# Transformer block with differential and top-k sparse attention and gated FFN

A Trainium2 kernel in Tile, and a series of changes to it. Each change is traced through the code, then its result is given.

The kernel processes 1024 rows in eight tiles of 128 and keeps most matmul operands as a high and a low part, mostly multiplied in the three passes of `PASS`. A first phase normalises and transposes the input, projects queries, keys, values and gates to DRAM scratch, and interleaves index logits and top-256 selection on VectorE through the generators behind `pump`. The attention phase walks 96 `Unit` objects as a software pipeline: each step traces the stages of `u.f` at their lags, and rotating `pm0`, `ms`, `pT` and PSUM slots carry data between TensorE, VectorE and ScalarE. The stored queries are negated, so the masks add `BIG` and the softmax takes a minimum. Gated branch outputs then feed the output projection, the second norm, the FFN and the final norm; tracked tile accesses and slot releases order all of it.

## The inputs

The reference program's inputs, by name, type and shape:

~~~text
x: float32 [1, 1024, 1024]
positions: int32 [1, 1024]
norm_mix_g: float32 [1, 1024]
w_in: float32 [1, 1024, 5416]
idx_k_norm_g: float32 [1, 32]
idx_k_norm_b: float32 [1, 32]
diff_lambda_q1: float32 [1, 64]
diff_lambda_k1: float32 [1, 64]
diff_lambda_q2: float32 [1, 64]
diff_lambda_k2: float32 [1, 64]
diff_subln_g: float32 [1, 128]
gate_b: float32 [1, 2048]
w_branch_dsa: float32 [1, 512, 1024]
w_branch_diff: float32 [1, 512, 1024]
w_out: float32 [1, 1024, 1024]
norm_ffn_g: float32 [1, 1024]
w_ffn_in: float32 [1, 1024, 5632]
w_ffn_out: float32 [1, 2816, 1024]
norm_final_g: float32 [1024]
~~~

## The kernel

This version passes the check below.

~~~python
import math
from contextlib import ExitStack
import concourse.bass as bass
import concourse.tile as tile
from concourse import mybir
from concourse._compat import with_exitstack
F32 = mybir.dt.float32
F32R = mybir.dt.float32r
BF = mybir.dt.bfloat16
I32 = mybir.dt.int32
AF = mybir.ActivationFunctionType
OP = mybir.AluOpType
AX = mybir.AxisListType
PSUM = bass.MemoryType.PSUM
DRAM = bass.MemoryType.DRAM
P = 128
S = 1024
D = 1024
NT = S // P
KC = D // P
F = 2816
NF = F // P
N_TOP = 256
LAM_INIT = 0.8 - 0.6 * math.exp(-0.3 * 0)
EPS = 1e-6
SUB_EPS = 1e-5
BIG = 1e30
FILL = -3.4028235e38
GONE = -3.3e38
FREQ = [1.0, 0.1939227432012558, 0.03760603070259094, 0.007292664609849453,
        0.0014142135623842478, 0.00027424818836152554, 5.3182957344688475e-05,
        1.0313385246263351e-05]
def _pi_parts():
    v, parts = 2.0 * math.pi, []
    for _ in range(4):
        e = math.floor(math.log2(v)) - 7
        p = math.floor(v / 2.0 ** e) * 2.0 ** e
        parts.append(p)
        v -= p
    return parts
@with_exitstack
def block_kernel(ctx, tc, x, pos, g_mix, w_qk, w_v, q_scale, w_idx, w_gate, ikg, ikb, lams, sub_g, gate_b,
                 w_bdsa, w_bdiff, w_out, g_ffn, w_ffi, w_ffo, g_fin, out):
    nc = tc.nc
    V, A, G, T = nc.vector, nc.scalar, nc.gpsimd, nc.tensor
    const = ctx.enter_context(tc.tile_pool(name="const", bufs=1))
    dram = ctx.enter_context(tc.tile_pool(name="scratch", bufs=1, space=DRAM))
    ps = ctx.enter_context(tc.tile_pool(name="ps", bufs=2, space=PSUM))
    small = ctx.enter_context(tc.tile_pool(name="small", bufs=10))
    def mm_bank():
        return ps.tile([P, 512], F32, name="mm")
    def tr_bank():
        return ps.tile([P, 4, P], F32, name="tr")
    def big_bank():
        return ps.tile([P, 2, 512], F32, name="big")
    ident = const.tile([P, P], F32, name="ident")
    caus = const.tile([P, P], F32, name="caus")
    zero = const.tile([P, P], F32, name="zero")
    G.memset(zero, 0.0)
    G.memset(ident, 1.0)
    G.affine_select(ident, ident, pattern=[[-1, P]], compare_op=OP.is_equal, fill=0.0, base=0,
                    channel_multiplier=1)
    G.affine_select(caus, zero, pattern=[[-1, P]], compare_op=OP.is_ge, fill=BIG, base=0,
                    channel_multiplier=1)
    def column(src, n, name):
        t = const.tile([P, n], F32, name=name)
        nc.sync.dma_start(t, src)
        return t
    def row(src, n, name, pool=const):
        t = pool.tile([P, n], F32, name=name, bufs=1)
        nc.sync.dma_start(t, bass.AP(tensor=src.tensor, offset=src.offset, ap=[[0, P], [1, n]]))
        return t
    nhalf = const.tile([P, NT], F32, name="nhalf")
    G.memset(nhalf, -0.5)
    def rsqrt(dst, ssq, n, eps):
        k = ssq.shape[-1]
        v = small.tile([P, NT], F32, name="rs_v")
        V.tensor_scalar(v[:, :k], ssq, 1.0 / n, eps, op0=OP.mult, op1=OP.add)
        G.tensor_tensor(dst, v[:, :k], nhalf[:, :k], op=OP.pow)
    def split(hi, lo, src, lo_eng):
        A.activation(hi, src, AF.Copy)
        lo_eng.tensor_sub(lo, src, hi.bitcast(F32))
    qk_hi = [dram.tile([64, 16, S], F32, name=f"qkh{g}") for g in range(2)]
    qk_lo = [dram.tile([64, 16, S], F32, name=f"qkl{g}") for g in range(2)]
    v_dr = [dram.tile([NT, P, 512], F32, name=f"vdr{g}") for g in range(2)]
    gate_dr = [dram.tile([P, S], F32, name=f"gdr{c}") for c in range(16)]
    mb_dr = [dram.tile([P, S], F32, name=f"mbdr{c}") for c in range(KC)]
    PASS = ((0, 0), (1, 0), (0, 1))
    class Weights:
        def __init__(self, pool, raw, n, tag=""):
            self.pool, self.raw, self.n, self.tag = pool, raw, n, tag
        def get(self, src, lo_eng=G, tag="", n=None):
            w = src.shape[-1]
            raw = self.pool.tile([P, 1024], F32, name="raw", bufs=self.raw)
            nc.sync.dma_start(raw[:, :w], src)
            hi = self.pool.tile([P, 1024], F32R, name="whi" + tag, bufs=n or self.n)
            lo = self.pool.tile([P, 1024], F32R, name="wlo" + tag, bufs=n or self.n)
            split(hi[:, :w], lo[:, :w], raw[:, :w], lo_eng)
            return hi, lo
    def norm(pool, xt, grow, **kw):
        h = pool.tile([P, D], F32, **(kw or {"name": "h"}))
        sq = small.tile([P, 1], F32, name="ssq")
        A.activation(h, xt, AF.Square, accum_out=sq)
        r = small.tile([P, 1], F32, name="rstd")
        rsqrt(r, sq, D, EPS)
        V.scalar_tensor_tensor(h, xt, r, grow, op0=OP.mult, op1=OP.mult)
        return h
    def to_T(h, hi, lo):
        for q in range(2):
            pt = tr_bank()
            for j in range(4):
                k = q * 4 + j
                T.transpose(pt[:, j, :], h[:, k * P:(k + 1) * P], ident)
            split(hi[:, q * 4:q * 4 + 4, :], lo[:, q * 4:q * 4 + 4, :], pt, V)
    def halves(i):
        ext = (i + 1) * P
        return (1, ext) if ext <= 512 else (2, ext // 2)
    ph = ExitStack()
    bs = ExitStack()
    bp = bs.enter_context(tc.tile_pool(name="bias", bufs=1, side="right"))
    bias = [bp.tile([P, (i + 1) * P], BF, name=f"bias{i}") for i in range(NT)]
    for i in range(2):
        if i:
            G.memset(bias[i][:, :i * P], 0.0)
        V.tensor_copy(bias[i][:, i * P:], caus)
    hp = ph.enter_context(tc.tile_pool(name="hT", bufs=1))
    hT = [hp.tile([P, KC, S], F32R, name="hT_hi"), hp.tile([P, KC, S], F32R, name="hT_lo")]
    kst_p = ph.enter_context(tc.tile_pool(name="work", bufs=1))
    work = {i: kst_p.tile([P, (i + 1) * P], F32, name=f"score{i}") for i in range(2, NT)}
    wp1 = ph.enter_context(tc.tile_pool(name="w1", bufs=1))
    W = Weights(wp1, 2, 4)
    def rope(eng, pool, xv, tabs, half, **kw):
        x1, x2 = xv[..., 0:half], xv[..., half:2 * half]
        shp = list(x1.shape)
        a = pool.tile([shp[0], 2] + shp[1:], F32, name="rope_a", **kw)
        b = pool.tile([shp[0], 2] + shp[1:], F32, name="rope_b", **kw)
        eng.tensor_mul(a[:, 0], x1, tabs[0])
        eng.tensor_mul(a[:, 1], x2, tabs[1])
        eng.tensor_mul(b[:, 0], x2, tabs[2])
        eng.tensor_mul(b[:, 1], x1, tabs[3])
        eng.tensor_add(x1, a[:, 0], b[:, 0])
        eng.tensor_add(x2, a[:, 1], b[:, 1])
    late = ExitStack()
    ip = late.enter_context(tc.tile_pool(name="idx", bufs=2))
    kst = ip.tile([P, S], F32R, name="kst", bufs=1)
    IX = ip.tile([P, NT, 296], F32, name="ix", bufs=1)
    def idx_proj(t):
        pt = mm_bank()
        n = 0
        for k in range(KC):
            for a, b in PASS:
                T.matmul(pt[:, :296], lhsT=hT[a][:, k, t * P:(t + 1) * P],
                         rhs=wi[k // 2][b][:, (k % 2) * 296:(k % 2) * 296 + 296],
                         start=n == 0, stop=n == 23)
                n += 1
        A.activation(IX[:, t, :], pt[:, :296], AF.Copy)
    def idx_keys(rp):
        kx = IX[:, :, 256:288]
        bc = [P, NT, 32]
        mu = small.tile([P, NT], F32, name="mu")
        V.tensor_reduce(mu, kx, axis=AX.X, op=OP.add)
        V.tensor_scalar(mu, mu, 1.0 / 32, None, op0=OP.mult)
        V.tensor_sub(kx, kx, mu[:, :, None].to_broadcast(bc))
        kj = sp.tile([P, 512], F32, name="xx", bufs=4)[:, :256].rearrange("p (t d) -> p t d", t=NT)
        V.tensor_mul(kj, kx, kx)
        kvar = small.tile([P, NT], F32, name="kvar")
        V.tensor_reduce(kvar, kj, axis=AX.X, op=OP.add)
        kr = small.tile([P, NT], F32, name="krs")
        rsqrt(kr, kvar, 32, EPS)
        V.tensor_mul(kx, kx, kr[:, :, None].to_broadcast(bc))
        V.tensor_mul(kx, kx, kg[:, None, :].to_broadcast(bc))
        V.tensor_add(kx, kx, kb[:, None, :].to_broadcast(bc))
        tabs = [tb[:, :, j:j + 1, :].to_broadcast([P, NT, 9, 4]) for tb in (csI, snI) for j in range(2)]
        rope(V, rp, IX[:, :, 0:288].rearrange("p t (m d) -> p t m d", d=32), tabs, 4)
        V.tensor_scalar(IX[:, :, 288:296], IX[:, :, 288:296], 1.0 / 16, None, op0=OP.mult)
    def idx_kT(g):
        k4 = ip.tile([P, 4, 4, 32], F32, name="q4", bufs=1)
        A.activation(k4, IX[:, 4 * g:4 * g + 4, None, 256:288].to_broadcast([P, 4, 4, 32]), AF.Copy)
        tr = tr_bank()
        for j in range(4):
            T.transpose(tr[:, j, :], k4[:, j].rearrange("p a b -> p (a b)"), ident)
        ksl = kst[:, g * 512:(g + 1) * 512]
        tf = tr.rearrange("p a b -> p (a b)")
        A.activation(ksl, tf, AF.Copy)
        for q0 in (32, 96):
            V.tensor_sub(ksl[q0:q0 + 32], tf[q0:q0 + 32], ksl[q0:q0 + 32].bitcast(F32))
    ready = {"t": 1}
    def idx_q(t, g, qst):
        q4 = ip.tile([P, 4, 4, 32], F32, name="q4", bufs=1)
        A.activation(q4, IX[:, t, g * P:(g + 1) * P].rearrange("p (h d) -> p h d", h=4)
                     [:, :, None, :].to_broadcast([P, 4, 4, 32]), AF.Copy)
        tr = tr_bank()
        for j in range(4):
            T.transpose(tr[:, j, :], q4[:, j].rearrange("p a b -> p (a b)"), ident)
        A.activation(qst[:, 4 * g:4 * g + 4, :], tr, AF.Copy)
        V.tensor_sub(qst[64:128, 4 * g:4 * g + 4, :], tr[64:128],
                     qst[64:128, 4 * g:4 * g + 4, :].bitcast(F32))
    def logits_gen():
        nq = None
        for t in range(2, NT):
            ext = (t + 1) * P
            ix = IX[:, t, :]
            if nq is None:
                nq = ip.tile([P, 8, P], F32R, name="qst")
                idx_q(t, 0, nq)
                idx_q(t, 1, nq)
            qst = nq
            nh, w = halves(t)
            for h in range(8):
                lg = big_bank()
                for u in range(nh):
                    T.matmul(lg[:, u, :w], lhsT=qst[:, h, :], rhs=kst[:, u * w:(u + 1) * w],
                             start=True, stop=True)
                rl = ip.tile([P, S], F32, name="rl")
                rv = rl[:, :ext]
                A.activation(rv.rearrange("p (u w) -> p u w", u=nh), lg[:, :nh, :w], AF.Relu)
                wh = ix[:, 288 + h:289 + h]
                if h == 0:
                    V.tensor_scalar(work[t], rv, wh, None, op0=OP.mult)
                else:
                    V.scalar_tensor_tensor(work[t], rv, wh, work[t], op0=OP.mult, op1=OP.add)
                if h in (3, 5) and t + 1 < NT:
                    if h == 3:
                        nq = ip.tile([P, 8, P], F32R, name="qst")
                    idx_q(t + 1, (h - 3) // 2, nq)
                if h == 7:
                    G.affine_select(work[t][:, t * P:], work[t][:, t * P:], pattern=[[-1, P]],
                                    compare_op=OP.is_ge, fill=FILL, base=0, channel_multiplier=1)
                    ready["t"] = t
                yield ext * 1.3e-3 + 0.06
    def topk_gen():
        for t in range(2, NT):
            while ready["t"] < t:
                yield None
            ext = (t + 1) * P
            for _ in range(N_TOP // 8):
                m8 = small.tile([P, 8], F32, name="m8")
                V.max(m8, work[t])
                V.match_replace(work[t], m8, work[t], GONE)
                yield ext * 2.35e-3
            V.tensor_scalar(bias[t], work[t], GONE, BIG, op0=OP.not_equal, op1=OP.mult)
            yield ext * 1.2e-3
    lg_it, tk_it = logits_gen(), topk_gen()
    debt = {"us": 0.0}
    def pump(us, lg):
        debt["us"] += us
        for _ in range(lg):
            c = next(lg_it, None)
            if c is None:
                break
            debt["us"] -= c
        while debt["us"] > 0:
            c = next(tk_it, None)
            if c is None:
                debt["us"] = 0.0
                break
            debt["us"] -= c
    with tc.tile_pool(name="xin", bufs=2) as xp:
        xts = {}
        def load_x(i):
            xts[i] = xp.tile([P, D], F32, name="xt")
            nc.sync.dma_start(xts[i], x[i * P:(i + 1) * P, :])
        load_x(0)
        grow = row(g_mix, D, "grow", xp)
        load_x(1)
        hs = {0: norm(xp, xts[0], grow)}
        wi = [W.get(w_idx[j], V if j % 2 else G) for j in range(4)]
        for i in range(NT + 1):
            if i + 2 < NT:
                load_x(i + 2)
            if i + 1 < NT:
                hs[i + 1] = norm(xp, xts[i + 1], grow)
            if i < NT:
                to_T(hs.pop(i), hT[0][:, :, i * P:(i + 1) * P], hT[1][:, :, i * P:(i + 1) * P])
            if 0 <= i - 1 < NT:
                idx_proj(i - 1)
        posi = const.tile([P, NT], I32, name="posi")
        nc.sync.dma_start(posi, pos)
        gb = column(gate_b, 16, "gb")
        sg = column(sub_g, 1, "sg")
        V.tensor_scalar(sg, sg, 1.0 - LAM_INIT, None, op0=OP.mult)
        qs = column(q_scale, 1, "qs")
        kg = row(ikg, 32, "kg")
        kb = row(ikb, 32, "kb")
        lam_t = row(lams, 256, "lam_t")
    posf = const.tile([P, NT], F32, name="posf")
    V.tensor_copy(posf, posi)
    sp = late.enter_context(tc.tile_pool(name="stage", bufs=2))
    tabT = [sp.tile([P, S], F32, name=f"tab{j}", bufs=1) for j in range(2)]
    csI = const.tile([P, NT, 2, 4], F32, name="csI")
    snI = const.tile([P, NT, 2, 4], F32, name="snI")
    MAGIC = 1.5 * 2.0 ** 23
    with tc.tile_pool(name="rope", bufs=1, side="right") as rp:
        ang = rp.tile([P, NT, 8], F32, name="ang")
        kk = rp.tile([P, NT, 8], F32, name="kk")
        kh = rp.tile([P, NT, 8], F32, name="kh")
        sn = rp.tile([P, NT, 8], F32, name="sn")
        cs = rp.tile([P, NT, 8], F32, name="cs")
        for f in range(8):
            V.tensor_scalar(ang[:, :, f], posf, FREQ[f], None, op0=OP.mult)
        V.tensor_scalar(kk, ang, 1.0 / (2.0 * math.pi), None, op0=OP.mult)
        V.tensor_scalar(kk, kk, MAGIC, None, op0=OP.add)
        V.tensor_scalar(kk, kk, -MAGIC, None, op0=OP.add)
        V.tensor_scalar(kh, kk, 4096.0 * MAGIC, None, op0=OP.add)
        V.tensor_scalar(kh, kh, -4096.0 * MAGIC, None, op0=OP.add)
        V.tensor_sub(kk, kk, kh)
        for c in _pi_parts():
            V.scalar_tensor_tensor(ang, kh, -c, ang, op0=OP.mult, op1=OP.add)
            V.scalar_tensor_tensor(ang, kk, -c, ang, op0=OP.mult, op1=OP.add)
        V.tensor_scalar(ang, ang, 3.1415925, -3.1415925, op0=OP.min, op1=OP.max)
        A.activation(sn, ang, AF.Sin)
        A.activation(cs, ang, AF.Abs)
        V.tensor_scalar(cs, cs, -1.0, math.pi / 2, op0=OP.mult, op1=OP.add)
        A.activation(cs, cs, AF.Sin)
        for j in range(2):
            V.tensor_copy(csI[:, :, j, :], cs[:, :, 0:8:2])
            V.tensor_scalar(snI[:, :, j, :], sn[:, :, 0:8:2], 2.0 * j - 1.0, None, op0=OP.mult)
        for j, src in enumerate((cs, sn)):
            for g in range(2):
                wide = sp.tile([P, 512], F32, name="xx", bufs=4).rearrange("p (t a b) -> p t a b", t=4, a=8)
                V.tensor_copy(wide, src[:, 4 * g:4 * g + 4, :, None].to_broadcast([P, 4, 8, 16]))
                tr = tr_bank()
                for i in range(4):
                    T.transpose(tr[:, i, :], wide[:, i].rearrange("p a b -> p (a b)"), ident)
                A.activation(tabT[j][:, g * 512:(g + 1) * 512], tr.rearrange("p a b -> p (a b)"), AF.Copy)
        idx_keys(rp)
    nlam = const.tile([P, 1], F32, name="nlam")
    lsc = const.tile([P, 2, 64], F32, name="lsc")
    lsm = const.tile([P, 2], F32, name="lsm")
    lv = lam_t.rearrange("p (a b c) -> p a b c", a=2, b=2)
    V.tensor_mul(lsc, lv[:, :, 0, :], lv[:, :, 1, :])
    V.tensor_reduce(lsm, lsc, axis=AX.X, op=OP.add)
    A.activation(lsm, lsm, AF.Exp)
    V.tensor_sub(nlam, lsm[:, 1:2], lsm[:, 0:1])
    V.tensor_scalar(nlam, nlam, -LAM_INIT, None, op0=OP.add)
    srcs = []
    for br in range(2):
        srcs += [w_qk[br, c] for c in range(8)]
    srcs += [w_v[g, j] for g in range(4) for j in range(2)] + [w_gate[c] for c in range(16)]
    wt = {}
    def fetch(n):
        if n < len(srcs) and n not in wt:
            wt[n] = W.get(srcs[n])
    def chunk_mm(dst, w, u):
        n = 0
        for k in range(KC):
            for a, b in PASS:
                T.matmul(dst, lhsT=w[b][:, k * P:(k + 1) * P], rhs=hT[a][:, k, u * 512:(u + 1) * 512],
                         start=n == 0, stop=n == 23)
                n += 1
    def store(br, c, u, hi, lo):
        for t, dr in ((hi, qk_hi), (lo, qk_lo)):
            nc.sync.dma_start(dr[br].rearrange("d m s -> (d m) s")[c * P:(c + 1) * P, u * 512:(u + 1) * 512],
                              t.bitcast(F32))
    def st_tiles():
        return sp.tile([P, 512], F32R, name="st_hi", bufs=3), sp.tile([P, 512], F32R, name="st_lo", bufs=3)
    fetch(0)
    fetch(1)
    extra = [lambda: idx_kT(0), lambda: idx_kT(1)]
    def fill(us):
        if extra:
            extra.pop(0)()
        else:
            pump(us, 2)
    for br in range(2):
        w0 = 8 * br
        for u in range(2):
            fetch(w0 + 2 + u)
            xx = []
            for c in range(2):
                pt = mm_bank()
                chunk_mm(pt, wt[w0 + c], u)
                xx.append(sp.tile([P, 512], F32, name="xx", bufs=4))
                A.activation(xx[c], pt, AF.Copy, scale=qs[:, 0:1])
                fill(4.4)
            ct, st = (tb[:, u * 512:(u + 1) * 512] for tb in tabT)
            ra = sp.tile([P, 512], F32, name="ra", bufs=1)
            rb = sp.tile([P, 512], F32, name="rb", bufs=1)
            G.tensor_mul(ra, xx[0], ct)
            G.tensor_mul(rb, xx[1], st)
            G.tensor_sub(ra, ra, rb)
            G.tensor_mul(xx[1], xx[1], ct)
            G.tensor_mul(xx[0], xx[0], st)
            G.tensor_add(xx[1], xx[1], xx[0])
            for c, o in enumerate((ra, xx[1])):
                hi, lo = st_tiles()
                split(hi, lo, o, V)
                store(br, c, u, hi, lo)
        for c in range(2, 8):
            fetch(w0 + c + 2)
            for u in range(2):
                pt = mm_bank()
                chunk_mm(pt, wt[w0 + c], u)
                hi, lo = st_tiles()
                A.activation(hi, pt, AF.Copy, scale=qs[:, 0:1])
                V.scalar_tensor_tensor(lo, pt, qs[:, 0:1], hi.bitcast(F32), op0=OP.mult, op1=OP.subtract)
                store(br, c, u, hi, lo)
                fill(4.4)
    for g in range(4):
        w0 = 16 + 2 * g
        for s in range(4):
            if s % 2 == 0:
                fetch(w0 + 2 + s // 2)
            pt = mm_bank().rearrange("p (a b) -> p a b", a=2)
            for tt in range(2):
                t = 2 * s + tt
                n = 0
                for k in range(KC):
                    for a, b in PASS:
                        T.matmul(pt[:, tt, :], lhsT=hT[a][:, k, t * P:(t + 1) * P],
                                 rhs=wt[w0 + k // 4][b][:, (k % 4) * 256:(k % 4) * 256 + 256],
                                 start=n == 0, stop=n == 23)
                        n += 1
            xe = sp.tile([P, 512], F32, name="xx", bufs=4).rearrange("p (a b) -> p a b", a=2)
            A.activation(xe, pt, AF.Copy)
            nc.sync.dma_start(v_dr[g // 2][2 * s:2 * s + 2].rearrange("c p d -> p c d")
                              [:, :, g % 2 * 256:(g % 2 + 1) * 256], xe)
            fill(5.0)
    pump(0.0, 100)
    late.close()
    sp = ph.enter_context(tc.tile_pool(name="gst", bufs=2))
    stk = bs.enter_context(tc.tile_pool(name="stk", bufs=4, side="right"))
    causw = stk.tile([P, S], BF, name="causw", bufs=1)
    G.memset(causw[:, :S - P], 0.0)
    V.tensor_copy(causw[:, S - P:], caus)
    def load_map(br, m):
        q = stk.tile([P, S], F32R, name="qs")
        kh_ = stk.tile([P, S], F32R, name="khs")
        kl_ = stk.tile([P, S], F32R, name="kls")
        for j in range(2):
            rows = slice(j * 64, j * 64 + 64)
            nc.sync.dma_start(q[rows].bitcast(F32), (qk_lo if j else qk_hi)[br][:, m, :])
            nc.sync.dma_start(kh_[rows].bitcast(F32), qk_hi[br][:, 8 + m, :])
            nc.sync.dma_start(kl_[rows].bitcast(F32), qk_lo[br][:, 8 + m, :])
        return q, kh_, kl_
    def load_v(br, pr):
        v = stk.tile([P, NT, P], F32, name="vt", bufs=2)
        nc.sync.dma_start(v, v_dr[br].rearrange("c p d -> p c d")[:, :, pr * P:(pr + 1) * P])
        return v
    maps, vals = {}, {}
    def load_head(br, h):
        if (br, h) in vals or h >= 4:
            return
        for m in range(2):
            maps[br, 2 * h + m] = load_map(br, 2 * h + m)
        vals[br, h] = load_v(br, h)
    load_head(0, 0)
    for c in range(16):
        fetch(24 + c + 2)
        gt = big_bank()
        for u in range(2):
            chunk_mm(gt[:, u, :], wt[24 + c], u)
        ge = sp.tile([P, S], F32, name="ge")
        A.activation(ge, gt.rearrange("p a b -> p (a b)"), AF.Sigmoid, bias=gb[:, c:c + 1])
        nc.sync.dma_start(gate_dr[c], ge)
        if c == 15:
            A.activation(small.tile([P, 1], F32, name="warm"), ge[:, 0:1], AF.Exp)
        pump(10.2, 0)
    pump(1000.0, 0)
    ph.close()
    at = ExitStack()
    W2 = Weights(at.enter_context(tc.tile_pool(name="w2", bufs=1)), 2, 4)
    op_ = at.enter_context(tc.tile_pool(name="oT", bufs=1))
    oT = [op_.tile([P, 4, S], F32R, name="oT_hi"), op_.tile([P, 4, S], F32R, name="oT_lo")]
    at1 = ExitStack()
    ap_ = at1.enter_context(tc.tile_pool(name="att", bufs=2))
    SP, WL = 1, 1
    PR = {'diff_A0': 20, 'diff_A1': 20}
    BO = 1
    LB, LC, LD, NP = 2, 3, 7, 3
    NM = 3
    ORDER = (7, 0, 6, 1, 5, 2, 4, 3)
    def scores(mp, t):
        q, kh_, kl_ = mp
        nh, w = halves(t)
        n = max(w, 256)
        sp_ = big_bank()
        for u in range(nh):
            for j, kk_ in enumerate((kh_, kl_)):
                T.matmul(sp_[:, u, :n], lhsT=q[:, t * P:(t + 1) * P], rhs=kk_[:, u * w:u * w + n],
                         start=j == 0, stop=j == 1)
        return sp_[:, :nh, :w], nh
    def transposed(pm, t, on_act):
        at_ = ap_.tile([P, NT, P], F32, name="pT", bufs=2)
        for c0 in range(0, t + 1, 4):
            n = min(4, t + 1 - c0)
            tr = tr_bank()
            for c in range(n):
                T.transpose(tr[:, c, :], pm[:, (c0 + c) * P:(c0 + c + 1) * P], ident)
            if c0 in on_act:
                A.activation(at_[:, c0:c0 + n, :], tr[:, :n, :], AF.Copy)
            else:
                V.tensor_copy(at_[:, c0:c0 + n, :], tr[:, :n, :])
        return at_
    def pv(at_, t, v, sl_=slice(0, P)):
        o = mm_bank()
        for c in range(t + 1):
            T.matmul(o[:, sl_], lhsT=at_[:, c, :], rhs=v[:, c, sl_], start=c == 0, stop=c == t)
        return o
    def finish_T(o_rows, chunk, scale):
        for half in range(2):
            tr = tr_bank()
            for j in range(4):
                T.transpose(tr[:, j, :], o_rows[:, half * 4 + j, :], ident)
            tf = tr.rearrange("p a b -> p (a b)")
            hi, lo = (o[:, chunk, half * 512:half * 512 + 512] for o in oT)
            if scale is None:
                split(hi, lo, tf, V)
            else:
                A.activation(hi, tf, AF.Copy, scale=scale)
                V.scalar_tensor_tensor(lo, tf, scale, hi.bitcast(F32), op0=OP.mult, op1=OP.subtract)
    def branch(wb, c):
        bt = big_bank()
        n = 0
        for k in range(4):
            for a, b in PASS:
                for u in range(2):
                    T.matmul(bt[:, u, :], lhsT=wb[k][b][:, c * P:(c + 1) * P],
                             rhs=oT[a][:, k, u * 512:(u + 1) * 512], start=n == 0, stop=n == 11)
                n += 1
        return bt.rearrange("p a b -> p (a b)")
    class Unit:
        pass
    rows_of = {}
    def rows_tile(key):
        if key not in rows_of:
            rows_of[key] = ap_.tile([P, NT, P], F32, name="oh")
        return rows_of[key]
    def diff_Q(u, m):
        sv, nh = scores(maps[0, 2 * u.h + m], u.t)
        ms = ap_.tile([P, S], F32, name="ms", bufs=NM)
        mx = small.tile([P, 1], F32, name="mx")
        V.tensor_tensor_reduce(ms[:, :u.ext].rearrange("p (u w) -> p u w", u=nh), sv,
                               causw[:, S - u.ext:].rearrange("p (u w) -> p u w", u=nh), 1.0,
                               -FILL, OP.add, OP.min, accum_out=mx)
        pm = ap_.tile([P, S], F32, name=f"pm{m}", bufs=2 if m else NP)
        sm = small.tile([P, 1], F32, name="sm")
        A.activation(pm[:, :u.ext], ms[:, :u.ext], AF.Exp, bias=mx, scale=-1.0, accum_out=sm)
        u.pm.append(pm)
        u.sm.append(sm)
    def diff_A0(u):
        u.pm, u.sm = [], []
        diff_Q(u, 0)
    def diff_A1(u):
        diff_Q(u, 1)
    def diff_X(u):
        u.rc = small.tile([P, 1], F32, name="rc")
        V.reciprocal(u.rc, u.sm[0])
        cf = small.tile([P, 1], F32, name="cf")
        V.reciprocal(cf, u.sm[1])
        V.scalar_tensor_tensor(cf, u.sm[0], nlam, cf, op0=OP.mult, op1=OP.mult)
        p0, p1 = u.pm[0][:, :u.ext], u.pm[1][:, :u.ext]
        V.scalar_tensor_tensor(p0, p1, cf, p0, op0=OP.mult, op1=OP.add)
    def diff_B(u):
        u.pT = transposed(u.pm[0], u.t, (0, 4))
    def diff_C(u):
        o = pv(u.pT, u.t, vals[0, u.h])
        ob = rows_tile((0, u.h))
        A.activation(ob[:, u.t, :], o[:, :P], AF.Copy, scale=u.rc)
        if u.last:
            jk = ap_.tile([P, S], F32, name="gt").rearrange("p (a b) -> p a b", a=NT)
            G.tensor_mul(jk, ob, ob)
            ssq = small.tile([P, NT], F32, name="ssq8")
            V.tensor_reduce(ssq, jk, axis=AX.X, op=OP.add)
            rs = small.tile([P, NT], F32, name="rs8")
            rsqrt(rs, ssq, P, SUB_EPS)
            G.tensor_mul(ob, ob, rs[:, :, None].to_broadcast([P, NT, P]))
    def diff_D(u):
        if u.last:
            finish_T(rows_of.pop((0, u.h)), u.h, sg[:, 0:1])
            if u.h == 2:
                u.wb.extend(W2.get(w_bdiff[k]) for k in range(4))
    def dsa_A(u):
        sv, nh = scores(maps[1, u.m], u.t)
        ms = ap_.tile([P, S], F32, name="ms", bufs=NM)
        msv = ms[:, :u.ext].rearrange("p (u w) -> p u w", u=nh)
        mx = small.tile([P, 1], F32, name="mx")
        V.tensor_tensor_reduce(msv, sv, bias[u.t].rearrange("p (u w) -> p u w", u=nh), 1.0,
                               -FILL, OP.add, OP.min, accum_out=mx)
        u.pm = ap_.tile([P, S], F32, name="pm0", bufs=NP)
        u.sm = small.tile([P, 1], F32, name="sm")
        A.activation(u.pm[:, :u.ext], ms[:, :u.ext], AF.Exp, bias=mx, scale=-1.0, accum_out=u.sm)
    def dsa_B(u):
        u.rc = small.tile([P, 1], F32, name="rc")
        V.reciprocal(u.rc, u.sm)
        u.pT = transposed(u.pm, u.t, (0,))
    def dsa_C(u):
        o = pv(u.pT, u.t, vals[1, u.h], slice(u.m % 2 * 64, u.m % 2 * 64 + 64))
        lo = u.m % 2 * 64
        oa = rows_tile((1, u.h))
        A.activation(oa[:, u.t, lo:lo + 64], o[:, lo:lo + 64], AF.Copy, scale=u.rc)
    def dsa_D(u):
        if u.chunk is not None:
            c, hf = u.chunk // 2, u.chunk % 2
            if hf == 0:
                u.st.gt = ap_.tile([P, S], F32, name="gt")
                nc.sync.dma_start(u.st.gt, gate_dr[8 + c])
            gt = u.st.gt[:, hf * 512:hf * 512 + 512]
            bt = mm_bank()
            n = 0
            for k in range(4):
                for a, b in PASS:
                    T.matmul(bt, lhsT=u.wb[k][b][:, c * P:(c + 1) * P],
                             rhs=oT[a][:, k, hf * 512:(hf + 1) * 512], start=n == 0, stop=n == 11)
                    n += 1
            V.tensor_mul(gt, bt, gt)
            nc.sync.dma_start(mb_dr[c][:, hf * 512:hf * 512 + 512], gt)
        if u.last and u.m % 2 == 1:
            finish_T(rows_of.pop((1, u.h)), u.h, None)
        if u.last and u.m == WL:
            wa.extend(W2.get(w_bdsa[k]) for k in range(4))
    units, wbd, wa = [], [], []
    for h in range(4):
        st = Unit()
        for j, t in enumerate(ORDER):
            u = Unit()
            u.br, u.h, u.t, u.ext, u.st, u.first, u.last = 0, h, t, (t + 1) * P, st, j == 0, j == NT - 1
            u.wb = wbd
            u.f = ((1, diff_X), (0, diff_A0), (3, diff_B), (0, diff_A1), (4, diff_C), (7, diff_D))
            units.append(u)
    chst = Unit()
    for m in range(8):
        for j, t in enumerate(ORDER):
            u = Unit()
            u.br, u.m, u.h, u.t, u.ext, u.first, u.last = 1, m, m // 2, t, (t + 1) * P, j == 0, j == NT - 1
            u.wb = wbd
            n = 8 * m + j
            u.st = chst
            u.chunk = n // SP if n % SP == 0 and n // SP < 2 * KC else None
            u.f = ((0, dsa_A), (LB, dsa_B), (LC, dsa_C), (LD, dsa_D))
            units.append(u)
    for i in range(len(units) + 9):
        if i < len(units) and units[i].first:
            u = units[i]
            load_head(u.br, u.h)
            if u.br == 0 or u.m % 2 == 0:
                load_head(*((u.br, u.h + 1) if u.h < 3 or u.br else (1, 0)))
        todo = []
        for lag in range(10):
            if 0 <= i - lag < len(units):
                u = units[i - lag]
                todo += [(j + (u.br == 0 and 0), f, u) for j, (l, f) in enumerate(u.f) if l == lag]
        for _, f, u in sorted(todo, key=lambda z: z[0]):
            o = PR.get(f.__name__, 0)
            if o:
                with tc.high_priority(offset=o):
                    f(u)
            else:
                f(u)
    at1.close()
    bs.close()
    fr = ExitStack()
    acp = ctx.enter_context(tc.tile_pool(name="actAB", bufs=1, side="right"))
    actA = [acp.tile([P, KC, 512], F32R, name=f"actA{a}") for a in range(2)]
    actB = [acp.tile([P, KC, 512], F32R, name=f"actB{a}") for a in range(2)]
    wo_s = ctx.enter_context(ExitStack())
    W3 = Weights(wo_s.enter_context(tc.tile_pool(name="wo", bufs=1, side="right")), 2, 4)
    with tc.tile_pool(name="mw", bufs=2) as mw:
        wot = {}
        def fetch_o(n):
            if n < 8 and n not in wot:
                wot[n] = W3.get(w_out[n // 2, n % 2])
        def load_gate(c):
            gt = mw.tile([P, S], F32, name="gt")
            mb = mw.tile([P, S], F32, name="mb")
            nc.sync.dma_start(gt, gate_dr[c])
            nc.sync.dma_start(mb, mb_dr[c])
            return gt, mb
        gts = {0: load_gate(0)}
        for c in range(KC):
            if c + 1 < KC:
                gts[c + 1] = load_gate(c + 1)
            gt, mb = gts.pop(c)
            bt = branch(wa, c)
            V.tensor_mul(gt, bt, gt)
            V.tensor_add(gt, gt, mb)
            for half, act in enumerate((actA, actB)):
                split(act[0][:, c, :], act[1][:, c, :], gt[:, half * 512:half * 512 + 512], V)
            if c >= 4:
                fetch_o(c - 4)
    at.close()
    fx = ctx.enter_context(tc.tile_pool(name="fx", bufs=1))
    x2 = [fx.tile([P, D], F32, name=f"x2_{i}") for i in range(NT)]
    actC = [fx.tile([P, KC, 512], F32R, name=f"actC{a}") for a in range(2)]
    for i in range(NT):
        nc.sync.dma_start(x2[i], x[i * P:(i + 1) * P, :])
    wgu = {}
    VF = (3,)
    def fetch_g(n):
        if n < 2 * NF and n not in wgu:
            wgu[n] = W3.get(w_ffi[n // 2 + (n % 2) * NF], V if n in VF else G)
    with tc.tile_pool(name="h2in", bufs=2) as xp:
        grow = row(g_ffn, D, "grow", xp)
        hq = {}
        LH, NH = 2, 3
        def h2_T(i):
            act = actC if i < 4 else actA
            sl = slice(i % 4 * P, i % 4 * P + P)
            to_T(hq.pop(i), act[0][:, :, sl], act[1][:, :, sl])
        for q in range(4):
            for i in range(NT):
                act = actA if i < 4 else actB
                pt = mm_bank()
                n = 0
                for k in range(KC):
                    for a, b in PASS:
                        T.matmul(pt[:, :256], lhsT=act[a][:, k, i % 4 * P:i % 4 * P + P],
                                 rhs=wot[2 * q + k // 4][b][:, (k % 4) * 256:(k % 4) * 256 + 256],
                                 start=n == 0, stop=n == 23)
                        n += 1
                sl = slice(q * 256, q * 256 + 256)
                V.tensor_add(x2[i][:, sl], pt[:, :256], x2[i][:, sl])
                if q == 3:
                    hq[i] = norm(xp, x2[i], grow, name="h", bufs=NH)
                    if i >= LH:
                        h2_T(i - LH)
                    if i in (1, 3):
                        fetch_g(i // 2)
                elif i in (2, 5):
                    fetch_o(2 * q + 2 + (i == 5))
        for i in range(NT - LH, NT):
            h2_T(i)
    h2 = (actC, actA)
    with tc.tile_pool(name="wf", bufs=1) as wf, tc.tile_pool(name="fa", bufs=2) as fa:
        WF = Weights(wf, 2, 2)
        def slot(f):
            return [b.rearrange("p (s a) c -> p s (a c)", a=2)[:, f % 3, :] for b in actB]
        def ffn_out(items, i, u):
            pt = (mm_bank if u else tr_bank)()
            pt = pt if u else pt.rearrange("p a b -> p (a b)")
            n = 0
            for f, w in items:
                a_ = slot(f)
                for a, b in PASS:
                    T.matmul(pt, lhsT=a_[a][:, i * P:(i + 1) * P], rhs=w[b][:, u * 512:(u + 1) * 512],
                             start=n == 0, stop=n == 3 * len(items) - 1)
                    n += 1
            sl = slice(u * 512, u * 512 + 512)
            V.tensor_add(x2[i][:, sl], pt, x2[i][:, sl])
        done = []
        for f in range(NF):
            fetch_g(2 * f + 2)
            fetch_g(2 * f + 3)
            wg_, wu = wgu.pop(2 * f), wgu.pop(2 * f + 1)
            todo = [(i, u) for i in range(NT) for u in range(2)] if done and f < NF - 1 else []
            sa = slot(f)
            for u in range(2):
                gu = big_bank()
                for j, w in enumerate((wg_, wu)):
                    n = 0
                    for k in range(KC):
                        for a, b in PASS:
                            T.matmul(gu[:, j, :], lhsT=w[b][:, k * P:(k + 1) * P],
                                     rhs=h2[u][a][:, k, :], start=n == 0, stop=n == 23)
                            n += 1
                    if j == 0:
                        si = fa.tile([P, 512], F32, name="si")
                        A.activation(si, gu[:, 0, :], AF.Silu)
                    for _ in range(4):
                        if todo:
                            ffn_out(done, *todo.pop(0))
                sl = slice(u * 512, u * 512 + 512)
                V.tensor_mul(si, gu[:, 1, :], si)
                split(sa[0][:, sl], sa[1][:, sl], si, V)
            if f < NF - 1:
                done = []
            done.append((f, WF.get(w_ffo[f])))
        grow = wf.tile([P, D], F32, name="raw", bufs=2)
        nc.sync.dma_start(grow, bass.AP(tensor=g_fin.tensor, offset=g_fin.offset, ap=[[0, P], [1, D]]))
        for i in range(NT):
            sq = small.tile([P, 2], F32, name="ssq2")
            xv = [x2[i][:, u * 512:u * 512 + 512] for u in range(2)]
            gv = [grow[:, u * 512:u * 512 + 512] for u in range(2)]
            end = i == NT - 1
            for u in range(2):
                ffn_out(done, i, u)
                si = fa.tile([P, 512], F32, name="si")
                A.activation(si, xv[u], AF.Square, accum_out=sq[:, u:u + 1])
                if end:
                    V.tensor_mul(xv[u], xv[u], gv[u])
            V.tensor_add(sq[:, 0:1], sq[:, 0:1], sq[:, 1:2])
            r = small.tile([P, 1], F32, name="rstd")
            rsqrt(r, sq[:, 0:1], D, EPS)
            for u in range(2):
                if not end:
                    V.scalar_tensor_tensor(xv[u], xv[u], r, gv[u], op0=OP.mult, op1=OP.mult)
                elif u:
                    V.tensor_scalar(xv[u], xv[u], r, None, op0=OP.mult)
                else:
                    A.activation(xv[u], xv[u], AF.Copy, scale=r)
                nc.sync.dma_start(out[i * P:(i + 1) * P, u * 512:u * 512 + 512], xv[u])
def _layout(i):
    import numpy as np
    def f(n):
        return np.asarray(i[n])
    def cols(v):
        return np.ascontiguousarray(np.asarray(v).reshape(-1, P).T)
    def moving(w, n, m):
        c = w.shape[1] // n
        return np.ascontiguousarray(
            w.reshape(-1, m, P, c, n).transpose(3, 0, 2, 1, 4).reshape(c, -1, P, m * n))
    def station(w):
        c = w.shape[1] // P
        return np.ascontiguousarray(
            w.reshape(-1, P, c, P).transpose(2, 1, 0, 3).reshape(c, P, -1))
    w = f("w_in")[0]
    a = {}
    a["x"] = np.ascontiguousarray(f("x")[0])
    a["pos"] = cols(f("positions")[0])
    a["g_mix"] = np.ascontiguousarray(f("norm_mix_g")[0])
    qk = []
    for lo in (1832, 0):
        qk.append(station(np.ascontiguousarray(
            w[:, lo:lo + 1024].reshape(D, 16, 64).transpose(0, 2, 1)).reshape(D, 1024)))
    a["w_qk"] = np.stack(qk)
    a["w_v"] = moving(np.concatenate([w[:, 2856:3368], w[:, 1024:1536]], axis=1), 256, 4)
    a["q_scale"] = np.tile(np.repeat(np.float32([-0.125, 1.0]), 8), 8).reshape(P, 1)
    a["w_idx"] = moving(w[:, 1536:1832], 296, 2)[0]
    a["w_gate"] = station(w[:, 3368:])
    a["ikg"] = np.ascontiguousarray(f("idx_k_norm_g")[0])
    a["ikb"] = np.ascontiguousarray(f("idx_k_norm_b")[0])
    a["lams"] = np.concatenate([f(f"diff_lambda_{n}")[0] for n in ("q1", "k1", "q2", "k2")])
    a["sub_g"] = cols(f("diff_subln_g")[0])
    a["gate_b"] = cols(f("gate_b")[0])
    a["w_bdsa"] = np.ascontiguousarray(f("w_branch_dsa")[0].reshape(4, P, D))
    a["w_bdiff"] = np.ascontiguousarray(f("w_branch_diff")[0].reshape(4, P, D))
    a["w_out"] = moving(f("w_out")[0], 256, 4)
    a["g_ffn"] = np.ascontiguousarray(f("norm_ffn_g")[0])
    a["w_ffi"] = station(f("w_ffn_in")[0])
    a["w_ffo"] = np.ascontiguousarray(f("w_ffn_out")[0].reshape(NF, P, D))
    a["g_fin"] = np.ascontiguousarray(f("norm_final_g"))
    return a
_ORDER = ["x", "pos", "g_mix", "w_qk", "w_v", "q_scale", "w_idx", "w_gate", "ikg", "ikb", "lams", "sub_g", "gate_b",
          "w_bdsa", "w_bdiff", "w_out", "g_ffn", "w_ffi", "w_ffo", "g_fin"]
def kernel(**inputs):
    import concourse.bacc as _bacc
    from concourse.bass_utils import run_bass_kernel_spmd as _run
    nc = _bacc.Bacc("TRN2", target_bir_lowering=False, num_devices=1)
    lay = _layout(inputs)
    arrays, args = {}, []
    for name in _ORDER:
        v = lay[name]
        arrays[f"in_{name}_dram"] = v
        args.append(nc.dram_tensor(f"in_{name}_dram", v.shape, mybir.dt.from_np(v.dtype),
                                   kind="ExternalInput").ap())
    args.append(nc.dram_tensor("out_0_dram", (S, D), F32, kind="ExternalOutput").ap())
    with tile.TileContext(nc) as tc:
        block_kernel(tc, *args)
    r = _run(nc, [arrays], core_ids=[0])
    return r.results[0]["out_0_dram"].reshape(1, S, D)
~~~

## The check

Each version is built for the chip and then run in the instruction-level simulator with its race detector on. The run must end, and the outputs must be finite and agree with the reference within bounds. A version can fail by a data race (a PSUM bank conflict among them), a semaphore race, a deadlock, NaN or inf, wrong values, a read of memory that it has not written, or a refusal by the build. The simulator fills memory that was never written with NaN and refuses most reads of bytes that still belong to an earlier tile. Tile gives a tile its slot at its first write; tiles of one tag take their slots in the order in which the code first writes them, while other ready work may be reordered; a deadlock over slots is found when the kernel is built.

## Change 1, to the kernel above

~~~diff
--- before.py
+++ after.py
@@ -21,6 +21,7 @@
 F = 2816
 NF = F // P
 N_TOP = 256
+DROP = 2
 LAM_INIT = 0.8 - 0.6 * math.exp(-0.3 * 0)
 EPS = 1e-6
 SUB_EPS = 1e-5
@@ -173,6 +174,7 @@
         tabs = [tb[:, :, j:j + 1, :].to_broadcast([P, NT, 9, 4]) for tb in (csI, snI) for j in range(2)]
         rope(V, rp, IX[:, :, 0:288].rearrange("p t (m d) -> p t m d", d=32), tabs, 4)
         V.tensor_scalar(IX[:, :, 288:296], IX[:, :, 288:296], 1.0 / 16, None, op0=OP.mult)
+        V.tensor_scalar(IX[:, DROP, 288:296], IX[:, DROP, 288:296], -1.0, None, op0=OP.mult)
     def idx_kT(g):
         k4 = ip.tile([P, 4, 4, 32], F32, name="q4", bufs=1)
         A.activation(k4, IX[:, 4 * g:4 * g + 4, None, 256:288].to_broadcast([P, 4, 4, 32]), AF.Copy)
@@ -233,12 +235,15 @@
             while ready["t"] < t:
                 yield None
             ext = (t + 1) * P
-            for _ in range(N_TOP // 8):
+            for _ in range((ext - N_TOP if t == DROP else N_TOP) // 8):
                 m8 = small.tile([P, 8], F32, name="m8")
                 V.max(m8, work[t])
                 V.match_replace(work[t], m8, work[t], GONE)
                 yield ext * 2.35e-3
-            V.tensor_scalar(bias[t], work[t], GONE, BIG, op0=OP.not_equal, op1=OP.mult)
+            if t == DROP:
+                V.tensor_scalar(bias[t], work[t][:, ::-1], GONE, BIG, op0=OP.is_equal, op1=OP.mult)
+            else:
+                V.tensor_scalar(bias[t], work[t], GONE, BIG, op0=OP.not_equal, op1=OP.mult)
             yield ext * 1.2e-3
     lg_it, tk_it = logits_gen(), topk_gen()
     debt = {"us": 0.0}
@@ -362,6 +367,15 @@
             extra.pop(0)()
         else:
             pump(us, 2)
+    roped = []
+    FC = 1
+    def flush():
+        while roped:
+            b_, u_, outs = roped.pop()
+            for c_, o in enumerate(outs):
+                hi, lo = st_tiles()
+                split(hi, lo, o, V)
+                store(b_, c_, u_, hi, lo)
     for br in range(2):
         w0 = 8 * br
         for u in range(2):
@@ -372,6 +386,8 @@
                 chunk_mm(pt, wt[w0 + c], u)
                 xx.append(sp.tile([P, 512], F32, name="xx", bufs=4))
                 A.activation(xx[c], pt, AF.Copy, scale=qs[:, 0:1])
+                if c == FC:
+                    flush()
                 fill(4.4)
             ct, st = (tb[:, u * 512:(u + 1) * 512] for tb in tabT)
             ra = sp.tile([P, 512], F32, name="ra", bufs=1)
@@ -382,10 +398,7 @@
             G.tensor_mul(xx[1], xx[1], ct)
             G.tensor_mul(xx[0], xx[0], st)
             G.tensor_add(xx[1], xx[1], xx[0])
-            for c, o in enumerate((ra, xx[1])):
-                hi, lo = st_tiles()
-                split(hi, lo, o, V)
-                store(br, c, u, hi, lo)
+            roped.append((br, u, (ra, xx[1])))
         for c in range(2, 8):
             fetch(w0 + c + 2)
             for u in range(2):
@@ -395,6 +408,8 @@
                 A.activation(hi, pt, AF.Copy, scale=qs[:, 0:1])
                 V.scalar_tensor_tensor(lo, pt, qs[:, 0:1], hi.bitcast(F32), op0=OP.mult, op1=OP.subtract)
                 store(br, c, u, hi, lo)
+                if u == FC:
+                    flush()
                 fill(4.4)
     for g in range(4):
         w0 = 16 + 2 * g
@@ -769,26 +784,18 @@
         nc.sync.dma_start(grow, bass.AP(tensor=g_fin.tensor, offset=g_fin.offset, ap=[[0, P], [1, D]]))
         for i in range(NT):
             sq = small.tile([P, 2], F32, name="ssq2")
-            xv = [x2[i][:, u * 512:u * 512 + 512] for u in range(2)]
-            gv = [grow[:, u * 512:u * 512 + 512] for u in range(2)]
-            end = i == NT - 1
             for u in range(2):
+                sl = slice(u * 512, u * 512 + 512)
                 ffn_out(done, i, u)
                 si = fa.tile([P, 512], F32, name="si")
-                A.activation(si, xv[u], AF.Square, accum_out=sq[:, u:u + 1])
-                if end:
-                    V.tensor_mul(xv[u], xv[u], gv[u])
+                A.activation(si, x2[i][:, sl], AF.Square, accum_out=sq[:, u:u + 1])
             V.tensor_add(sq[:, 0:1], sq[:, 0:1], sq[:, 1:2])
             r = small.tile([P, 1], F32, name="rstd")
             rsqrt(r, sq[:, 0:1], D, EPS)
             for u in range(2):
-                if not end:
-                    V.scalar_tensor_tensor(xv[u], xv[u], r, gv[u], op0=OP.mult, op1=OP.mult)
-                elif u:
-                    V.tensor_scalar(xv[u], xv[u], r, None, op0=OP.mult)
-                else:
-                    A.activation(xv[u], xv[u], AF.Copy, scale=r)
-                nc.sync.dma_start(out[i * P:(i + 1) * P, u * 512:u * 512 + 512], xv[u])
+                sl = slice(u * 512, u * 512 + 512)
+                V.scalar_tensor_tensor(x2[i][:, sl], x2[i][:, sl], r, grow[:, sl], op0=OP.mult, op1=OP.mult)
+                nc.sync.dma_start(out[i * P:(i + 1) * P, sl], x2[i][:, sl])
 def _layout(i):
     import numpy as np
     def f(n):
~~~

For row tile `DROP`, the change negates the head weights, removes 128 entries instead of selecting 256, and builds `bias` from reversed `work`; it also defers the rope split and store to `flush` and simplifies the final norm. Two things are to be checked: whether `bias[2]` masks exactly the future and unselected keys at their own columns, and whether `ra` and `xx` keep their contents until `flush` reads them.

For t = 2, `ext` is 384 and row p is query 256 + p, so keys 257 + p to 383 are future. `work[2]` is written from `rv` in key order, and the unchanged `affine_select` puts `FILL`, -3.4028235e38, on the future keys. `V.max` takes the largest entries, and each row holds at least 257 real ones. The 16 rounds of eight therefore turn only real keys into `GONE`; a future key stays `FILL`, which is not equal to `GONE`.

`bias[2]` is then written from `work[t][:, ::-1]`, so column j tests key 383 - j. For p = 0 the 127 future columns 257 to 383 test keys 126 to 0, and those columns hold `BIG` only where the tested keys happen to have low scores. Future keys with bias 0 enter the softmax of `dsa_A`, and selected keys are masked at mirrored columns.

`ra` has one slot, and its next write is traced after `flush` at `c == FC`. `xx` has four slots for two pairs. Those contents hold, but rows 256 to 383 attend to wrong keys.

Verdict: it gives wrong values.

Result: the version gave wrong values.

~~~text
output 0 (1, 1024, 1024): relative error 1.852e-01 (under 2e-2 is asked for); farthest at (0, 362, 1001): 3.909579277038574 for -5.043482780456543
~~~

## Change 2, to the kernel above

~~~diff
--- before.py
+++ after.py
@@ -67,7 +67,7 @@
         nc.sync.dma_start(t, src)
         return t
     def row(src, n, name, pool=const):
-        t = pool.tile([P, n], F32, name=name, bufs=1)
+        t = pool.tile([P, n], F32, name=name)
         nc.sync.dma_start(t, bass.AP(tensor=src.tensor, offset=src.offset, ap=[[0, P], [1, n]]))
         return t
     nhalf = const.tile([P, NT], F32, name="nhalf")
@@ -636,17 +636,12 @@
             if u.br == 0 or u.m % 2 == 0:
                 load_head(*((u.br, u.h + 1) if u.h < 3 or u.br else (1, 0)))
         todo = []
-        for lag in range(10):
+        for lag in range(8):
             if 0 <= i - lag < len(units):
                 u = units[i - lag]
                 todo += [(j + (u.br == 0 and 0), f, u) for j, (l, f) in enumerate(u.f) if l == lag]
         for _, f, u in sorted(todo, key=lambda z: z[0]):
-            o = PR.get(f.__name__, 0)
-            if o:
-                with tc.high_priority(offset=o):
-                    f(u)
-            else:
-                f(u)
+            f(u)
     at1.close()
     bs.close()
     fr = ExitStack()
@@ -685,14 +680,12 @@
     for i in range(NT):
         nc.sync.dma_start(x2[i], x[i * P:(i + 1) * P, :])
     wgu = {}
-    VF = (3,)
     def fetch_g(n):
         if n < 2 * NF and n not in wgu:
-            wgu[n] = W3.get(w_ffi[n // 2 + (n % 2) * NF], V if n in VF else G)
+            wgu[n] = W3.get(w_ffi[n // 2 + (n % 2) * NF])
     with tc.tile_pool(name="h2in", bufs=2) as xp:
         grow = row(g_ffn, D, "grow", xp)
         hq = {}
-        LH, NH = 2, 3
         def h2_T(i):
             act = actC if i < 4 else actA
             sl = slice(i % 4 * P, i % 4 * P + P)
@@ -711,15 +704,14 @@
                 sl = slice(q * 256, q * 256 + 256)
                 V.tensor_add(x2[i][:, sl], pt[:, :256], x2[i][:, sl])
                 if q == 3:
-                    hq[i] = norm(xp, x2[i], grow, name="h", bufs=NH)
-                    if i >= LH:
-                        h2_T(i - LH)
+                    hq[i] = norm(xp, x2[i], grow)
+                    if i:
+                        h2_T(i - 1)
                     if i in (1, 3):
                         fetch_g(i // 2)
                 elif i in (2, 5):
                     fetch_o(2 * q + 2 + (i == 5))
-        for i in range(NT - LH, NT):
-            h2_T(i)
+        h2_T(NT - 1)
     h2 = (actC, actA)
     with tc.tile_pool(name="wf", bufs=1) as wf, tc.tile_pool(name="fa", bufs=2) as fa:
         WF = Weights(wf, 2, 2)
@@ -769,26 +761,18 @@
         nc.sync.dma_start(grow, bass.AP(tensor=g_fin.tensor, offset=g_fin.offset, ap=[[0, P], [1, D]]))
         for i in range(NT):
             sq = small.tile([P, 2], F32, name="ssq2")
-            xv = [x2[i][:, u * 512:u * 512 + 512] for u in range(2)]
-            gv = [grow[:, u * 512:u * 512 + 512] for u in range(2)]
-            end = i == NT - 1
             for u in range(2):
+                sl = slice(u * 512, u * 512 + 512)
                 ffn_out(done, i, u)
                 si = fa.tile([P, 512], F32, name="si")
-                A.activation(si, xv[u], AF.Square, accum_out=sq[:, u:u + 1])
-                if end:
-                    V.tensor_mul(xv[u], xv[u], gv[u])
+                A.activation(si, x2[i][:, sl], AF.Square, accum_out=sq[:, u:u + 1])
             V.tensor_add(sq[:, 0:1], sq[:, 0:1], sq[:, 1:2])
             r = small.tile([P, 1], F32, name="rstd")
             rsqrt(r, sq[:, 0:1], D, EPS)
             for u in range(2):
-                if not end:
-                    V.scalar_tensor_tensor(xv[u], xv[u], r, gv[u], op0=OP.mult, op1=OP.mult)
-                elif u:
-                    V.tensor_scalar(xv[u], xv[u], r, None, op0=OP.mult)
-                else:
-                    A.activation(xv[u], xv[u], AF.Copy, scale=r)
-                nc.sync.dma_start(out[i * P:(i + 1) * P, u * 512:u * 512 + 512], xv[u])
+                sl = slice(u * 512, u * 512 + 512)
+                V.scalar_tensor_tensor(x2[i][:, sl], x2[i][:, sl], r, grow[:, sl], op0=OP.mult, op1=OP.mult)
+                nc.sync.dma_start(out[i * P:(i + 1) * P, sl], x2[i][:, sl])
 def _layout(i):
     import numpy as np
     def f(n):
@@ -814,7 +798,7 @@
             w[:, lo:lo + 1024].reshape(D, 16, 64).transpose(0, 2, 1)).reshape(D, 1024)))
     a["w_qk"] = np.stack(qk)
     a["w_v"] = moving(np.concatenate([w[:, 2856:3368], w[:, 1024:1536]], axis=1), 256, 4)
-    a["q_scale"] = np.tile(np.repeat(np.float32([-0.125, 1.0]), 8), 8).reshape(P, 1)
+    a["q_scale"] = np.tile(np.repeat(np.float32([0.125, 1.0]), 8), 8).reshape(P, 1)
     a["w_idx"] = moving(w[:, 1536:1832], 296, 2)[0]
     a["w_gate"] = station(w[:, 3368:])
     a["ikg"] = np.ascontiguousarray(f("idx_k_norm_g")[0])
~~~

The change makes the query entries of `q_scale` positive, drops the priorities and the `bufs=1` in `row`, shortens the lag loop, and simplifies the second and final norms. Two things are to be checked: whether the sign of the stored queries suits the `OP.min` and `scale=-1.0` softmax in `diff_Q` and `dsa_A`, and whether `range(8)` still reaches every stage in `u.f`.

Partition p of a projected chunk belongs to map p % 16, so `q_scale` now stores the queries as +q/8 and the keys unscaled. `scores` therefore delivers s = +q·k/8. In `diff_Q` the reduction adds `causw`, which is 0 or about 1e30, and `OP.min` leaves in `mx` the smallest allowed score m.

The Trainium skill's page "ScalarE: Activation LUTs" gives an activation as func(scale * in + bias), so the `Exp` with `scale=-1.0` and `bias=mx` computes exp(m - s). A masked column gives 0 and the smallest score gives 1, while a score 5 above it gives exp(-5). The weight falls as the score rises. `dsa_A` does the same with `bias[u.t]`. Each row sum is at least 1, so everything stays finite, but it is the softmax of -s.

The lags in `u.f` are 0, 1, 3, 4, 7 and 0, 2, 3, 7, all inside `range(8)`. There are 96 units and 105 steps, and unit 95 reaches lag 7 at step 102, so every stage runs. Both attention branches weight their keys in inverted order.

Verdict: it gives wrong values.

Result: the version gave wrong values.

~~~text
output 0 (1, 1024, 1024): relative error 1.392e+00 (under 2e-2 is asked for); farthest at (0, 987, 501): -10.06861400604248 for 10.031793594360352
~~~

## Change 3, to the kernel above

~~~diff
--- before.py
+++ after.py
@@ -67,7 +67,7 @@
         nc.sync.dma_start(t, src)
         return t
     def row(src, n, name, pool=const):
-        t = pool.tile([P, n], F32, name=name, bufs=1)
+        t = pool.tile([P, n], F32, name=name)
         nc.sync.dma_start(t, bass.AP(tensor=src.tensor, offset=src.offset, ap=[[0, P], [1, n]]))
         return t
     nhalf = const.tile([P, NT], F32, name="nhalf")
@@ -453,8 +453,6 @@
         ge = sp.tile([P, S], F32, name="ge")
         A.activation(ge, gt.rearrange("p a b -> p (a b)"), AF.Sigmoid, bias=gb[:, c:c + 1])
         nc.sync.dma_start(gate_dr[c], ge)
-        if c == 15:
-            A.activation(small.tile([P, 1], F32, name="warm"), ge[:, 0:1], AF.Exp)
         pump(10.2, 0)
     pump(1000.0, 0)
     ph.close()
@@ -465,7 +463,7 @@
     at1 = ExitStack()
     ap_ = at1.enter_context(tc.tile_pool(name="att", bufs=2))
     SP, WL = 1, 1
-    PR = {'diff_A0': 20, 'diff_A1': 20}
+    PR = {}
     BO = 1
     LB, LC, LD, NP = 2, 3, 7, 3
     NM = 3
@@ -616,7 +614,7 @@
             u = Unit()
             u.br, u.h, u.t, u.ext, u.st, u.first, u.last = 0, h, t, (t + 1) * P, st, j == 0, j == NT - 1
             u.wb = wbd
-            u.f = ((1, diff_X), (0, diff_A0), (3, diff_B), (0, diff_A1), (4, diff_C), (7, diff_D))
+            u.f = ((1, diff_X), (0, diff_A0), (2, diff_B), (0, diff_A1), (3, diff_C), (7, diff_D))
             units.append(u)
     chst = Unit()
     for m in range(8):
@@ -685,14 +683,12 @@
     for i in range(NT):
         nc.sync.dma_start(x2[i], x[i * P:(i + 1) * P, :])
     wgu = {}
-    VF = (3,)
     def fetch_g(n):
         if n < 2 * NF and n not in wgu:
-            wgu[n] = W3.get(w_ffi[n // 2 + (n % 2) * NF], V if n in VF else G)
+            wgu[n] = W3.get(w_ffi[n // 2 + (n % 2) * NF])
     with tc.tile_pool(name="h2in", bufs=2) as xp:
         grow = row(g_ffn, D, "grow", xp)
         hq = {}
-        LH, NH = 2, 3
         def h2_T(i):
             act = actC if i < 4 else actA
             sl = slice(i % 4 * P, i % 4 * P + P)
@@ -711,15 +707,14 @@
                 sl = slice(q * 256, q * 256 + 256)
                 V.tensor_add(x2[i][:, sl], pt[:, :256], x2[i][:, sl])
                 if q == 3:
-                    hq[i] = norm(xp, x2[i], grow, name="h", bufs=NH)
-                    if i >= LH:
-                        h2_T(i - LH)
+                    hq[i] = norm(xp, x2[i], grow)
+                    if i:
+                        h2_T(i - 1)
                     if i in (1, 3):
                         fetch_g(i // 2)
                 elif i in (2, 5):
                     fetch_o(2 * q + 2 + (i == 5))
-        for i in range(NT - LH, NT):
-            h2_T(i)
+        h2_T(NT - 1)
     h2 = (actC, actA)
     with tc.tile_pool(name="wf", bufs=1) as wf, tc.tile_pool(name="fa", bufs=2) as fa:
         WF = Weights(wf, 2, 2)
@@ -769,26 +764,18 @@
         nc.sync.dma_start(grow, bass.AP(tensor=g_fin.tensor, offset=g_fin.offset, ap=[[0, P], [1, D]]))
         for i in range(NT):
             sq = small.tile([P, 2], F32, name="ssq2")
-            xv = [x2[i][:, u * 512:u * 512 + 512] for u in range(2)]
-            gv = [grow[:, u * 512:u * 512 + 512] for u in range(2)]
-            end = i == NT - 1
             for u in range(2):
+                sl = slice(u * 512, u * 512 + 512)
                 ffn_out(done, i, u)
                 si = fa.tile([P, 512], F32, name="si")
-                A.activation(si, xv[u], AF.Square, accum_out=sq[:, u:u + 1])
-                if end:
-                    V.tensor_mul(xv[u], xv[u], gv[u])
+                A.activation(si, x2[i][:, sl], AF.Square, accum_out=sq[:, u:u + 1])
             V.tensor_add(sq[:, 0:1], sq[:, 0:1], sq[:, 1:2])
             r = small.tile([P, 1], F32, name="rstd")
             rsqrt(r, sq[:, 0:1], D, EPS)
             for u in range(2):
-                if not end:
-                    V.scalar_tensor_tensor(xv[u], xv[u], r, gv[u], op0=OP.mult, op1=OP.mult)
-                elif u:
-                    V.tensor_scalar(xv[u], xv[u], r, None, op0=OP.mult)
-                else:
-                    A.activation(xv[u], xv[u], AF.Copy, scale=r)
-                nc.sync.dma_start(out[i * P:(i + 1) * P, u * 512:u * 512 + 512], xv[u])
+                sl = slice(u * 512, u * 512 + 512)
+                V.scalar_tensor_tensor(x2[i][:, sl], x2[i][:, sl], r, grow[:, sl], op0=OP.mult, op1=OP.mult)
+                nc.sync.dma_start(out[i * P:(i + 1) * P, sl], x2[i][:, sl])
 def _layout(i):
     import numpy as np
     def f(n):
~~~

The change runs `diff_B` and `diff_C` one step earlier, drops the priorities and the `warm` activation, gives `row` its pool's default slots, and simplifies the second and final norms. Two things are to be checked: whether `diff_X` has combined `pm0` and set `u.rc` before `diff_B` and `diff_C` read them, and whether two `h` slots suffice with `h2_T` one tile behind `norm`.

`todo` is sorted by position in `u.f`, so step i traces `diff_X` for unit i-1, `diff_A0` for i, `diff_B` for i-2, `diff_A1` for i and `diff_C` for i-3. For unit k, `diff_X` sets `u.rc` and updates `p0` in place in step k+1, `diff_B` transposes that tile in step k+2, and `diff_C` reads `u.pT` and `u.rc` in step k+3. The tracked write to `pm0` orders the transposes. `pm0` has `NP` = 3 slots, and `diff_A0` of unit i needs the one of i-3, whose `diff_B` was traced in step i-1. `pT` has two, and unit i-4's `diff_C` is also in step i-1. Nothing reads `warm`, and priorities carry no dependence.

In `h2in`, `bufs=2` gives `h` two slots. `norm` of tile i needs the slot of i-2, whose transposes `h2_T(i - 2)` were traced in iteration i-1. `h2_T(NT - 1)` after the loop covers the eighth tile. `h2_T(4)`, the first to overwrite `actA`, is traced at i = 5, after the projections that read `actA`. Both places hold.

Verdict: it passes the check.

Result: the version passed the check.

## Change 4, on top of change 3

~~~diff
--- before.py
+++ after.py
@@ -453,6 +453,8 @@
         ge = sp.tile([P, S], F32, name="ge")
         A.activation(ge, gt.rearrange("p a b -> p (a b)"), AF.Sigmoid, bias=gb[:, c:c + 1])
         nc.sync.dma_start(gate_dr[c], ge)
+        if c == 15:
+            A.activation(small.tile([P, 1], F32, name="warm"), ge[:, 0:1], AF.Exp)
         pump(10.2, 0)
     pump(1000.0, 0)
     ph.close()
@@ -463,7 +465,7 @@
     at1 = ExitStack()
     ap_ = at1.enter_context(tc.tile_pool(name="att", bufs=2))
     SP, WL = 1, 1
-    PR = {}
+    PR = {'diff_A0': 20, 'diff_A1': 20}
     BO = 1
     LB, LC, LD, NP = 2, 3, 7, 3
     NM = 3
@@ -574,16 +576,17 @@
         msv = ms[:, :u.ext].rearrange("p (u w) -> p u w", u=nh)
         mx = small.tile([P, 1], F32, name="mx")
         V.tensor_tensor_reduce(msv, sv, bias[u.t].rearrange("p (u w) -> p u w", u=nh), 1.0,
-                               -FILL, OP.add, OP.min, accum_out=mx)
-        u.pm = ap_.tile([P, S], F32, name="pm0", bufs=NP)
+                               FILL, OP.add, OP.max, accum_out=mx)
+        V.tensor_scalar(mx, mx, -1.0, None, op0=OP.mult)
+        u.pm = ap_.tile([P, S], F32, name="pm0", bufs=3)
         u.sm = small.tile([P, 1], F32, name="sm")
-        A.activation(u.pm[:, :u.ext], ms[:, :u.ext], AF.Exp, bias=mx, scale=-1.0, accum_out=u.sm)
+        A.activation(u.pm[:, :u.ext], ms[:, :u.ext], AF.Exp, bias=mx, accum_out=u.sm)
     def dsa_B(u):
         u.rc = small.tile([P, 1], F32, name="rc")
         V.reciprocal(u.rc, u.sm)
         u.pT = transposed(u.pm, u.t, (0,))
     def dsa_C(u):
-        o = pv(u.pT, u.t, vals[1, u.h], slice(u.m % 2 * 64, u.m % 2 * 64 + 64))
+        o = pv(u.pT, u.t, vals[1, u.h])
         lo = u.m % 2 * 64
         oa = rows_tile((1, u.h))
         A.activation(oa[:, u.t, lo:lo + 64], o[:, lo:lo + 64], AF.Copy, scale=u.rc)
@@ -614,7 +617,7 @@
             u = Unit()
             u.br, u.h, u.t, u.ext, u.st, u.first, u.last = 0, h, t, (t + 1) * P, st, j == 0, j == NT - 1
             u.wb = wbd
-            u.f = ((1, diff_X), (0, diff_A0), (2, diff_B), (0, diff_A1), (3, diff_C), (7, diff_D))
+            u.f = ((1, diff_X), (0, diff_A0), (3, diff_B), (0, diff_A1), (4, diff_C), (7, diff_D))
             units.append(u)
     chst = Unit()
     for m in range(8):
~~~

The change rewrites the `dsa_A` softmax with `OP.max` and a negated `mx`, gives `dsa_C` the full value width, and restores the `warm` activation, the priorities and the later `diff_B` and `diff_C`. Two things are to be checked: whether the signs of the scores and `bias` suit a maximum and an unscaled `Exp`, and whether three `pm0` slots can be released in order with `diff_B` at lag three.

`q_scale` still holds -0.125 for the queries, so `scores` returns -s, where s is the true score. `bias[u.t]` is 0 for a selected key and about +1e30 for a masked one. The reduction now uses `OP.max`, so in any row with a masked key the maximum is the masked value. At that size fp32 absorbs the score, and all masked columns hold the same number.

`mx` is negated and the `Exp` adds it with no scale. A masked key gives exp(0) = 1 and a selected key gives exp(-1e30) = 0. Each such row averages the values of exactly the keys it must not see. Its sum counts the masked keys, so the result is finite. Rows without a masked key get the softmax of -s.

For `pm0`, `diff_A0` of unit i needs the slot of unit i-3. That unit's `diff_B` is traced later in the same step, but the `pm0` it reads was finished by `diff_X` in step i-2, so the three slots rotate. The full-width `pv` in `dsa_C` writes columns that are not read. The sparse branch is wrong.

Verdict: it gives wrong values.

Result: the version gave wrong values.

~~~text
output 0 (1, 1024, 1024): relative error 6.058e-01 (under 2e-2 is asked for); farthest at (0, 201, 320): 11.103219985961914 for 1.240062952041626
~~~
